# Attention score step on the tensor engine: matmuls on the partner head's rows added beside the first score block

A Trainium2 kernel in raw Bass, reviewed for correctness before it was run.

## The reference

~~~python
import math
import jax, jax.numpy as jnp
from jax import lax
import numpy as np
D_MODEL = 1024
BATCH = 1
SEQ = 512
DEPTH = 2
HEAD_DIM = 64
A_GROUPS = ((128, 1), (512, 4), (2048, 16))
A_HEADS_PER_GROUP = 4
A_N_GROUPS = len(A_GROUPS)
A_WIDTH = A_N_GROUPS * A_HEADS_PER_GROUP * HEAD_DIM
A_OUT = A_HEADS_PER_GROUP * HEAD_DIM
BLK = 128
B_CHUNK = 128
B_GROUPS = 4
B_WIDTH = 512
B_GROUP_DIM = B_WIDTH // B_GROUPS
C_WINDOWS = (2, 4, 8, 16)
C_GROUPS = len(C_WINDOWS)
C_WIDTH = 512
C_GROUP_DIM = C_WIDTH // C_GROUPS
N_BRANCH = 3
D_FF = 2816
EPS = 1e-6
Q_OFF = 0
K_OFF = Q_OFF + A_WIDTH
V_OFF = K_OFF + A_WIDTH
UB_OFF = V_OFF + A_WIDTH
VB_OFF = UB_OFF + B_WIDTH
C_OFF = VB_OFF + B_WIDTH
G_OFF = C_OFF + C_WIDTH
IN_WIDTH = G_OFF + N_BRANCH * D_MODEL
kernel_name = "hybrid_dilated_gmlp_pool_macaron"
def rms_norm(x, g):
    xf = x.astype(jnp.float32)
    y = xf * lax.rsqrt(jnp.mean(xf * xf, axis=-1, keepdims=True) + EPS)
    return (y * g.astype(jnp.float32)).astype(x.dtype)
def layer_norm(x, g, b):
    xf = x.astype(jnp.float32)
    mu = jnp.mean(xf, axis=-1, keepdims=True)
    xc = xf - mu
    y = xc * lax.rsqrt(jnp.mean(xc * xc, axis=-1, keepdims=True) + EPS)
    return (y * g.astype(jnp.float32) + b.astype(jnp.float32)).astype(x.dtype)
def swiglu(h, w_gate, w_up, w_down):
    return (jax.nn.silu(h @ w_gate) * (h @ w_up)) @ w_down
def dilated_window_attention(q, k, v, window, dil):
    Bn, S, H, Dh = q.shape
    span = window // dil
    unit = dil * BLK
    S_pad = -(-S // unit) * unit
    L = S_pad // dil
    nb = L // BLK
    def to_strided(t):
        t = jnp.pad(t, ((0, 0), (0, S_pad - S), (0, 0), (0, 0)))
        t = t.reshape(Bn, L, dil, H, Dh).transpose(0, 2, 3, 1, 4)
        return t.reshape(Bn, dil, H, nb, BLK, Dh)
    qs, ks, vs = to_strided(q), to_strided(k), to_strided(v)
    prev = lambda t: jnp.pad(t, ((0, 0), (0, 0), (0, 0), (1, 0), (0, 0), (0, 0)))[:, :, :, :-1]
    kb = jnp.concatenate([prev(ks), ks], axis=4)
    vb = jnp.concatenate([prev(vs), vs], axis=4)
    qi = jnp.arange(BLK)[:, None] + BLK
    kj = jnp.arange(2 * BLK)[None, :]
    dist = qi - kj
    band = (dist >= 0) & (dist <= span)
    blk = jnp.arange(nb)[:, None, None]
    valid = band[None] & ~((blk == 0) & (kj[None] < BLK))
    scale = 1.0 / math.sqrt(Dh)
    s = jnp.einsum('brhnqc,brhnkc->brhnqk', qs, kb,
                   preferred_element_type=jnp.float32) * scale
    s = jnp.where(valid, s, -1e30)
    m = jnp.max(s, axis=-1, keepdims=True)
    p = jnp.exp(s - m)
    l = jnp.sum(p, axis=-1, keepdims=True)
    o = jnp.einsum('brhnqk,brhnkc->brhnqc', p, vb.astype(jnp.float32)) / l
    lse = (m + jnp.log(l))[..., 0]
    o = o.reshape(Bn, dil, H, L, Dh).transpose(0, 3, 1, 2, 4).reshape(Bn, S_pad, H, Dh)[:, :S]
    lse = lse.reshape(Bn, dil, H, L).transpose(0, 3, 1, 2).reshape(Bn, S_pad, H)[:, :S]
    return o, lse
def dilated_attention_mixture(q, k, v):
    outs, lses = [], []
    for g, (window, dil) in enumerate(A_GROUPS):
        o, lse = dilated_window_attention(q[:, :, g], k[:, :, g], v[:, :, g], window, dil)
        outs.append(o)
        lses.append(lse)
    w = jax.nn.softmax(jnp.stack(lses, axis=0), axis=0)
    o = jnp.sum(w[..., None] * jnp.stack(outs, axis=0), axis=0)
    Bn, S = o.shape[:2]
    return o.reshape(Bn, S, A_OUT).astype(q.dtype)
def spatial_gating(u, v, w_s, b_s, ln_g, ln_b):
    v = layer_norm(v, ln_g, ln_b)
    Bn, S, _ = v.shape
    nc = S // B_CHUNK
    vc = v.reshape(Bn, nc, B_CHUNK, B_GROUPS, B_GROUP_DIM)
    causal = jnp.tril(jnp.ones((B_CHUNK, B_CHUNK), dtype=bool))
    w = jnp.where(causal[None], w_s, 0.0).astype(v.dtype)
    mixed = jnp.einsum('gts,bnsgc->bntgc', w, vc) + b_s.T[None, None, :, :, None]
    return u * mixed.reshape(Bn, S, B_WIDTH)
def multiscale_pool(xc, w_c, scale_c):
    Bn, S, _ = xc.shape
    xg = xc.reshape(Bn, S, C_GROUPS, C_GROUP_DIM).astype(jnp.float32)
    cs = jnp.cumsum(xg, axis=1)
    t1 = jnp.arange(1, S + 1, dtype=jnp.float32)
    pooled = []
    for gi, w in enumerate(C_WINDOWS):
        c = cs[:, :, gi]
        shifted = jnp.pad(c, ((0, 0), (w, 0), (0, 0)))[:, :S]
        cnt = jnp.minimum(t1, float(w))[None, :, None]
        pooled.append((c - shifted) / cnt - xg[:, :, gi])
    pooled = jnp.stack(pooled, axis=2)
    y = jnp.einsum('bsgc,gcd->bsgd', pooled, w_c.astype(jnp.float32)) * scale_c.astype(jnp.float32)
    return y.reshape(Bn, S, C_WIDTH).astype(xc.dtype)
def setup_inputs(seed: int = 0) -> dict:
    key = jax.random.key(seed)
    ks = jax.random.split(key, 32)
    f32 = jnp.float32
    nrm = lambda k, shape, fan_in: jax.random.normal(k, shape, f32) * (fan_in ** -0.5)
    gain = lambda k, shape: 1.0 + 0.05 * jax.random.normal(k, shape, f32)
    small = lambda k, shape: 0.01 * jax.random.normal(k, shape, f32)
    L = DEPTH
    return {
        "x": jax.random.normal(ks[0], (BATCH, SEQ, D_MODEL), f32),
        "ffn1_norm": gain(ks[1], (L, D_MODEL)),
        "ffn1_w_gate": nrm(ks[2], (L, D_MODEL, D_FF), D_MODEL),
        "ffn1_w_up": nrm(ks[3], (L, D_MODEL, D_FF), D_MODEL),
        "ffn1_w_down": nrm(ks[4], (L, D_FF, D_MODEL), D_FF),
        "mix_norm": gain(ks[5], (L, D_MODEL)),
        "w_in": nrm(ks[6], (L, D_MODEL, IN_WIDTH), D_MODEL),
        "b_gate": small(ks[7], (L, N_BRANCH * D_MODEL)),
        "b_ln_g": gain(ks[8], (L, B_WIDTH)),
        "b_ln_b": small(ks[9], (L, B_WIDTH)),
        "b_w_s": nrm(ks[10], (L, B_GROUPS, B_CHUNK, B_CHUNK), B_CHUNK),
        "b_b_s": gain(ks[11], (L, B_GROUPS, B_CHUNK)),
        "c_w": nrm(ks[12], (L, C_GROUPS, C_GROUP_DIM, C_GROUP_DIM), C_GROUP_DIM),
        "c_scale": gain(ks[13], (L, C_GROUPS, C_GROUP_DIM)),
        "w_proj_a": nrm(ks[14], (L, A_OUT, D_MODEL), A_OUT),
        "w_proj_b": nrm(ks[15], (L, B_WIDTH, D_MODEL), B_WIDTH),
        "w_proj_c": nrm(ks[16], (L, C_WIDTH, D_MODEL), C_WIDTH),
        "w_out": nrm(ks[17], (L, D_MODEL, D_MODEL), D_MODEL),
        "ffn2_norm": gain(ks[18], (L, D_MODEL)),
        "ffn2_w_gate": nrm(ks[19], (L, D_MODEL, D_FF), D_MODEL),
        "ffn2_w_up": nrm(ks[20], (L, D_MODEL, D_FF), D_MODEL),
        "ffn2_w_down": nrm(ks[21], (L, D_FF, D_MODEL), D_FF),
        "final_norm": gain(ks[22], (D_MODEL,)),
    }
def reference(x, ffn1_norm, ffn1_w_gate, ffn1_w_up, ffn1_w_down, mix_norm, w_in, b_gate,
              b_ln_g, b_ln_b, b_w_s, b_b_s, c_w, c_scale, w_proj_a, w_proj_b, w_proj_c,
              w_out, ffn2_norm, ffn2_w_gate, ffn2_w_up, ffn2_w_down, final_norm):
    Bn, S, D = x.shape
    for i in range(DEPTH):
        x = x + 0.5 * swiglu(rms_norm(x, ffn1_norm[i]), ffn1_w_gate[i], ffn1_w_up[i], ffn1_w_down[i])
        h = rms_norm(x, mix_norm[i])
        z = h @ w_in[i]
        qkv_shape = (Bn, S, A_N_GROUPS, A_HEADS_PER_GROUP, HEAD_DIM)
        q = z[..., Q_OFF:K_OFF].reshape(qkv_shape)
        k = z[..., K_OFF:V_OFF].reshape(qkv_shape)
        v = z[..., V_OFF:UB_OFF].reshape(qkv_shape)
        y_a = dilated_attention_mixture(q, k, v)
        uv = jax.nn.gelu(z[..., UB_OFF:C_OFF], approximate=False)
        y_b = spatial_gating(uv[..., :B_WIDTH], uv[..., B_WIDTH:], b_w_s[i], b_b_s[i],
                             b_ln_g[i], b_ln_b[i])
        y_c = multiscale_pool(z[..., C_OFF:G_OFF], c_w[i], c_scale[i])
        gates = jax.nn.sigmoid(z[..., G_OFF:] + b_gate[i]).reshape(Bn, S, N_BRANCH, D)
        merged = (gates[:, :, 0] * (y_a @ w_proj_a[i])
                  + gates[:, :, 1] * (y_b @ w_proj_b[i])
                  + gates[:, :, 2] * (y_c @ w_proj_c[i]))
        x = x + merged @ w_out[i]
        x = x + 0.5 * swiglu(rms_norm(x, ffn2_norm[i]), ffn2_w_gate[i], ffn2_w_up[i], ffn2_w_down[i])
    return rms_norm(x, final_norm)
_drawn_inputs = setup_inputs
def setup_inputs(seed=0):
    import zlib
    import numpy as np
    out = dict(_drawn_inputs(seed))
    spreads = {}
    factors = {'b_gate': 8.0,
     'b_ln_g': 4.196,
     'b_ln_b': 31.628,
     'b_b_s': 2.793,
     'c_scale': 2.969,
     'ffn2_norm': 3.483}
    for name, (base, spread) in spreads.items():
        noise = np.random.default_rng([zlib.crc32(name.encode()), seed]).standard_normal(out[name].shape)
        drawn = base * np.exp(spread * noise) if base else spread * noise
        out[name] = __import__('jax').numpy.asarray(drawn.astype(out[name].dtype))
    for name, factor in factors.items():
        out[name] = (out[name] * factor).astype(out[name].dtype)
    return out
~~~

## The kernel before

This version passed the check below.

Parts that the change does not touch are left out, as marked.

~~~python
from contextlib import ExitStack, contextmanager
import concourse.bass as bass
from concourse import mybir
F32 = mybir.dt.float32
F32R = mybir.dt.float32r
BF16 = mybir.dt.bfloat16
I32 = mybir.dt.int32
ALU = mybir.AluOpType
ACT = mybir.ActivationFunctionType
P = 128
EPS = 1e-6
HEAD_DIM = 64
HEADS = 4
GROUPS = 3
WINDOW0 = 128
RES = 4
CHUNK = 128
POOL_WINDOWS = (2, 4, 8, 16)
PAD = 16
MASKED = -1e30
UNIT_K = 8
UNIT_N = 256
# ... lines 23 to 46 left out
def trunk(nc, x, ffn1_norm, ffn1_w_gate, ffn1_w_up, ffn1_w_down, mix_norm, w_in, b_gate, b_ln_g,
          b_ln_b, b_w_s, b_b_s, c_w, c_scale, w_proj_a, w_proj_b, w_proj_c, w_out, ffn2_norm,
          ffn2_w_gate, ffn2_w_up, ffn2_w_down, final_norm, out):
    DEPTH, D, FF = ffn1_w_gate.shape
    S = x.shape[1]
    KD = D // P
    KF = FF // P
    FF_UNITS = FF // UNIT_N
    D_PAIRS = D // UNIT_N
    TILES = S // P
    A_OUT = HEADS * HEAD_DIM
    A_WIDTH = GROUPS * A_OUT
    BW = b_ln_g.shape[1]
    KA, KB = A_OUT // P, BW // P
    Q_OFF, K_OFF, V_OFF = 0, A_WIDTH, 2 * A_WIDTH
    UB_OFF = 3 * A_WIDTH
    VB_OFF, C_OFF, G_OFF = UB_OFF + BW, UB_OFF + 2 * BW, UB_OFF + 3 * BW
    ATT = HEADS * RES
    KEYS = S + 2 * P
    QK_UNITS = ((0, 1), (2, 3), (4, 5))
    UNITS_PER_LAYER = 2 * (2 * FF_UNITS + D_PAIRS * 3) + 6 + GROUPS + 7 + 6 * D_PAIRS + D_PAIRS
    EV0, EV1 = 47, 47
    DOWN_K = [(k, min(k + UNIT_K, KF)) for k in range(0, KF, UNIT_K)]
    assert (S, D, TILES, RES, KD) == (4 * P, 8 * P, 4, 4, 8) and len(DOWN_K) == 3 and UNITS_PER_LAYER % 2 == 0
    assert FF % UNIT_N == 0 and D_PAIRS == 4 and BW == 2 * UNIT_N == S
    with ExitStack() as ctx:
# ... lines 73 to 75 left out
        KB_ = 1024
# ... lines 77 to 91 left out
        M = 118 * KB_
# ... lines 93 to 106 left out
        CP = PAD + S
# ... lines 108 to 134 left out
        T_FINAL = DEPTH * KD
        T_MIX = T_FINAL + KD
        T_FFN2 = T_MIX + DEPTH * KD
        T_BGATE = T_FFN2 + DEPTH * KD
        T_CSCALE = T_BGATE + DEPTH * 3 * KD
        N_VEC = T_CSCALE + DEPTH * KB
        assert N_VEC <= P
        TABLE_AT = 2 * S - P
        psum = [ctx.enter_context(nc.psum_tensor(f"psum{s}", [P, 2 * S], F32)) for s in range(2)]
        side = [ctx.enter_context(nc.psum_tensor(f"side{s}", [P, 2 * S], F32)) for s in range(2)]
        def sem(name):
            return ctx.enter_context(nc.semaphore(name))
# ... lines 147 to 198 left out
        SLOTS = 18
        MASK_STEPS = 1 + P // RES + (RES - 1) + 3 * RES
        OUT_DVE = ((0, 0, D), (2, 0, D), (3, 0, D // 2))
        OUT_ACT = ((1, 0, D), (3, D // 2, D))
        OUT_BANKS = (2, 1, 0, 1)
        def attended(s):
            if s in (0, 9) or not 0 < s < SLOTS:
                return None
            return s - 1 if s < 9 else s - 2
        def pair(t, d, n=2 * S):
            return t[:, bass.ds(d * (2 * S), n)]
        @block.sync
        def _(sp):
            counts = dict(split_made=Count())
            row = 0
            for vec in (ffn1_norm, final_norm, mix_norm, ffn2_norm, b_gate, c_scale):
                if len(vec.shape) == 1:
                    src = vec.rearrange("(k p) -> k p", p=P)
                elif len(vec.shape) == 2:
                    src = vec.rearrange("l (k p) -> (l k) p", p=P)
                else:
                    src = vec.rearrange("l k p -> (l k) p")
                sp.dma_start(vectors[row:row + src.shape[0], :], src).then_inc(vectors_loaded, 16)
# ... lines 222 to 231 left out
            load.slot = 0
            def view(w, layer, col, n, k0=0, k1=None):
                src = w[bass.ds(layer, 1)].rearrange("a (k p) n -> p (a k) n", p=P)
                return src[:, k0:k1 or src.shape[1], bass.ds(col, n)]
            def load_ffn(layer, w_gate, w_up, w_down):
                with rounds(sp, FF_UNITS, counts, split_made=2) as i:
# ... lines 238 to 243 left out
            with rounds(sp, DEPTH, counts, split_made=UNITS_PER_LAYER) as layer:
# ... lines 245 to 250 left out
                for jp in range(2):
                    for a in QK_UNITS:
                        views = [view(w_in, layer, (Q_OFF if c < GROUPS else K_OFF) + (c % GROUPS) * A_OUT + jp * P, P)
                                 for c in a]
                        if jp == 0 and a == QK_UNITS[2]:
                            load(views[0:1])
                            load(views[1:2])
                        else:
                            load(views)
                def load_merge(col):
                    for g in range(3):
                        load([view(w_in, layer, G_OFF + g * D + col, UNIT_N)])
                    for w in (w_proj_a, w_proj_b, w_proj_c):
                        load([view(w, layer, col, UNIT_N)])
                load_merge(0)
                with rounds(sp, D_PAIRS - 1, counts, split_made=6) as i:
# ... lines 267 to 276 left out
        def _(pool):
# ... lines 278 to 311 left out
            for layer in range(DEPTH):
                pool.wait_ge(side_evacuated[1], 4 + layer * 3)
                nc.gpsimd.affine_select(out=w_sT[:, :], in_=w_sT[:, :], compare_op=ALU.is_ge, fill=0.0, base=0,
                                        pattern=[[0, KB], [1, CHUNK]], channel_multiplier=-1).then_inc(w_sT_made, 1)
        @block.tensor
        def _(pe):
            counts = {k: Count() for k in ("ev0", "ev1", "sv0", "sv1", "h", "acc", "act", "w_sT", "pooled",
# ... lines 319 to 324 left out
            def begin_side(s):
                pe.wait_ge(side_evacuated[s], counts[f"sv{s}"].next())
                return side[s]
            def unit():
                pe.wait_ge(split_made, counts["unit"].next())
# ... lines 330 to 332 left out
            def columns(dst, w, x_hi, x_lo, ks, first, last, x_k0=0, need=None):
# ... lines 334 to 337 left out
                for c, k in order:
                    o = dst[:, c * S:(c + 1) * S]
                    if c == 0 and need:
                        need(k)
                    if True:
                        a = slice(k * UNIT_N + c * P, k * UNIT_N + (c + 1) * P)
                        b = slice((x_k0 + k) * S, (x_k0 + k + 1) * S)
                        for n, (l, r) in enumerate(((whi, x_hi), (whi, x_lo), (wlo, x_hi))):
                            mm = nc.tensor.matmul(o, l[:, a], r[:, b], start=first and k == ks[0] and n == 0,
                                                  stop=last and k == ks[-1] and n == 2)
                return mm
            def part(dst, w, x_hi, x_lo, q0, q1):
                whi, wlo = w
                for q in range(q0, q1):
                    c, k, n = q // (3 * KD), q // 3 % KD, q % 3
                    l, r = ((whi, x_hi), (whi, x_lo), (wlo, x_hi))[n]
                    mm = nc.tensor.matmul(dst[:, c * S:(c + 1) * S], l[:, k * UNIT_N + c * P:k * UNIT_N + (c + 1) * P],
                                          r[:, k * S:(k + 1) * S], start=(k == 0 and n == 0), stop=(k == KD - 1 and n == 2))
                return mm
            def one_column(o, w):
                whi, wlo = w
                for k in range(KD):
                    for n, (l, r) in enumerate(((whi, h_hi), (whi, h_lo), (wlo, h_hi))):
                        mm = nc.tensor.matmul(o, l[:, k * P:(k + 1) * P], r[:, k * S:(k + 1) * S],
                                              start=(k == 0 and n == 0), stop=(k == KD - 1 and n == 2))
                return mm
# ... lines 364 to 366 left out
            def norm_sums(by_token):
                pe.wait_ge(acc_ready, counts["acc"].next(1 + D_PAIRS))
                o = begin_side(0)
                for c in range(2):
                    mm = nc.tensor.matmul(o[:, 0:S], ones[:, :], acc[:, c * S:(c + 1) * S], start=(c == 0), stop=(c == 1))
                if by_token:
                    mm = token_sums(o, S)
                mm.then_inc(side_done[0], 1)
            def token_sums(o, at_col, n=2 * TILES):
                for t in range(n):
                    for c in range(2):
                        a = acc[:, c * S:(c + 1) * S]
                        a = a[:, t * P:(t + 1) * P] if t < TILES else \
                            a.rearrange("p (i r) -> p r i", r=RES)[:, t - TILES, :]
                        mm = nc.tensor.matmul(o[:, at_col + t:at_col + t + 1], a, ones[:, 0:1], start=(c == 0), stop=(c == 1))
                return mm
            def ffn():
                o = begin(0)
                columns(o, unit(), h_hi, h_lo, range(KD), True, True, need=need_h).then_inc(unit_done, 1)
                norm_sums(False)
                o = begin(1)
                columns(o, unit(), h_hi, h_lo, range(KD), True, True).then_inc(unit_done, 1)
                with rounds(pe, FF_UNITS - 1, counts, unit=2, ev0=1, ev1=1):
                    for s in range(2):
                        o = begin(s)
                        columns(o, unit(), h_hi, h_lo, range(KD), True, True).then_inc(unit_done, 1)
                counts["act"].next(FF_UNITS)
                with rounds(pe, D_PAIRS // 2, counts, unit=2 * len(DOWN_K), ev0=1, ev1=1):
# ... lines 395 to 402 left out
            for t in range(TILES):
                pe.wait_ge(x_loaded[t], 16)
                for k in range(KD):
                    if t == 1 and k == KD - 1:
                        pe.wait_ge(side_evacuated[1], counts["sv1"].next())
                    col = (k % 2) * S + t * P
                    mm = nc.tensor.transpose(outs[k // 2][:, col:col + P], x_in[:, t * D + k * P:t * D + (k + 1) * P],
                                             ident[:, :])
                    if t == TILES - 1 and k % 2 == 1:
                        mm.then_inc(turned, 1)
                if t == 0:
                    pe.wait_ge(vectors_loaded, 16 * 6)
                    nc.tensor.transpose(side[1][:, TABLE_AT:TABLE_AT + N_VEC], vectors[0:N_VEC, :],
                                        ident[0:N_VEC, 0:N_VEC]).then_inc(side_done[1], 1)
            with rounds(pe, DEPTH, counts, unit=UNITS_PER_LAYER, ev0=EV0, ev1=EV1,
# ... lines 418 to 420 left out
                o = begin(0)
                columns(o, unit(), h_hi, h_lo, range(KD), True, True, need=need_h).then_inc(unit_done, 1)
                norm_sums(True)
                pe.wait_ge(head_made, counts["head"].now(1))
                pe.wait_ge(params_loaded, 16 * 5 + layer * (16 * 5))
                o = begin_side(1)
                for g in range(KB):
                    mm = nc.tensor.transpose(o[:, g * P:(g + 1) * P], w_s[:, g * P:(g + 1) * P], ident[:, :])
                mm.then_inc(side_done[1], 1)
                o = begin(1)
                columns(o, unit(), h_hi, h_lo, range(KD), True, True).then_inc(unit_done, 1)
                def pool_out(s):
                    pe.wait_ge(pooled, counts["pooled"].next(2))
                    o = begin_side(s)
                    for c in range(2):
                        g = 2 * s + c
                        mm = nc.tensor.matmul(o[:, c * S:(c + 1) * S], cw[:, g * P:(g + 1) * P],
                                              c_pad[:, g * CP + PAD:(g + 1) * CP], start=True, stop=True)
                    mm.then_inc(side_done[s], 1)
                for u in range(2):
                    o = begin(u)
                    columns(o, unit(), h_hi, h_lo, range(KD), True, True).then_inc(unit_done, 1)
                    pool_out(u)
                def rows(s, n, x_of):
                    o = begin(s)
                    whi, wlo = unit()
                    for t in range(TILES):
                        d = o[:, t * UNIT_N:t * UNIT_N + n]
                        for k in range(KD):
                            b = slice(k * n, (k + 1) * n)
                            for m, (l, r) in enumerate(((h_hi, whi), (h_lo, whi), (h_hi, wlo))):
                                mm = nc.tensor.matmul(d, x_of(l[:, k * S:(k + 1) * S], t), r[:, b],
                                                      start=(k == 0 and m == 0), stop=(k == KD - 1 and m == 2))
                    mm.then_inc(unit_done, 1)
                natural = lambda a, t: a[:, t * P:(t + 1) * P]
                residue = lambda a, t: a.rearrange("p (i r) -> p r i", r=RES)[:, t, :]
                for u in range(2):
                    rows(u, UNIT_N, natural)
                for u in range(GROUPS):
                    rows(u % 2, UNIT_N, residue)
                    if u > 0:
                        s = u - 1
                        if u == 1:
                            pe.wait_ge(w_sT_made, counts["w_sT"].next())
                            pe.wait_ge(vb_ready, counts["vb"].next())
                        o = begin_side(s)
                        for c in range(2):
                            g = 2 * s + c
                            for t in range(TILES):
                                mm = nc.tensor.matmul(o[:, c * S + t * P:c * S + (t + 1) * P],
                                                      vb[:, t * BW + g * P:t * BW + (g + 1) * P],
                                                      w_sT[:, g * P:(g + 1) * P], start=True, stop=True)
                        mm.then_inc(side_done[s], 1)
                for s in (1, 0):
                    columns(begin(s), unit(), h_hi, h_lo, range(KD), True, True).then_inc(unit_done, 1)
                o = begin(1)
                for c in range(2):
                    one_column(o[:, c * S:(c + 1) * S], unit()).then_inc(unit_done, 1)
                def scores(n):
                    j, r = divmod(n, RES)
                    rows_ = slice((j % 2) * HEAD_DIM, (j % 2 + 1) * HEAD_DIM)
                    t = qk[j // 2]
                    o = begin_side(0)
                    col = 0
                    for g in range(GROUPS):
                        q, k = g * S + r * P, (GROUPS + g) * S
                        keys = t[rows_, k:k + S] if g == 0 else t[rows_, k + r * P:k + (r + 1) * P]
                        width = S if g == 0 else P
                        mm = nc.tensor.matmul(o[:, col:col + width], t[rows_, q:q + P], keys, start=True, stop=True)
                        col += width
                    mm.then_inc(side_done[0], 1)
                def transposes(n):
                    pe.wait_ge(p_made, counts["p"].next())
                    pe.wait_ge(head_made, counts["head"].next())
                    for c in range(KEYS // P):
                        mm = nc.tensor.transpose(side[1][:, c * P:(c + 1) * P], p_tile[n % 2][:, c * P:(c + 1) * P], ident[:, :])
                    mm.then_inc(pT_written, 1)
                def values(n):
                    j, r = divmod(n, RES)
                    pe.wait_ge(pT_made, counts["pT"].next())
                    out_rows = slice((j % 2) * HEAD_DIM, (j % 2 + 1) * HEAD_DIM)
                    o = side[1][out_rows, KEYS:KEYS + P]
                    for c in range(KEYS // P):
                        g, t = (0, c) if c < TILES else (c - TILES + 1, r)
                        col = t * A_WIDTH + g * A_OUT + j * HEAD_DIM
                        mm = nc.tensor.matmul(o, v[:, col:col + HEAD_DIM], pT[:, c * P:(c + 1) * P],
                                              start=(c == 0), stop=(c == KEYS // P - 1))
                    mm.then_inc(head_done, 1)
                pair_of = (0, 1, 0, 1, 0, 1)
                STEP = 3 * 2 * KD // 6
                for s in range(SLOTS):
                    m, third = divmod(s, 3)
                    this, after = attended(s), attended(s + 1)
                    if third == 0:
                        o = begin(pair_of[m])
                        w = unit()
                    if this is not None and after is not None:
                        scores(after)
                    start, end = 2 * STEP * third, 2 * STEP * (third + 1)
                    before, between = (STEP, STEP) if s < SLOTS - 1 else (STEP // 2, STEP - 2)
                    part(o, w, h_hi, h_lo, start, start + before)
                    if this is None:
                        if s == 0:
                            pe.wait_ge(side_evacuated[1], counts["sv1"].now(1))
                        pe.wait_ge(evacuated[1 - pair_of[m]], counts[f"ev{1 - pair_of[m]}"].now(1))
                        scores(after)
                    else:
                        transposes(this)
                    mm = part(o, w, h_hi, h_lo, start + before, start + before + between)
                    if third == 2 and s < SLOTS - 1:
                        mm.then_inc(unit_done, 1)
                    if this is not None:
                        values(this)
                part(o, w, h_hi, h_lo, start + before + between, end).then_inc(unit_done, 1)
                def project():
                    columns(begin(0), unit(), ya_hi, ya_lo, range(KA), True, True).then_inc(unit_done, 1)
                    columns(begin(1), unit(), yb_hi, yb_lo, range(KB), True, True).then_inc(unit_done, 1)
                    columns(begin(0), unit(), yc_hi, yc_lo, range(KB), True, True).then_inc(unit_done, 1)
                pe.wait_ge(head_made, counts["head"].now(1))
                pe.wait_ge(y_ready, counts["y"].next(2))
                project()
                with rounds(pe, D_PAIRS - 1, counts, unit=6, ev0=3, ev1=3):
                    for s in (1, 0, 1):
                        columns(begin(s), unit(), h_hi, h_lo, range(KD), True, True).then_inc(unit_done, 1)
                    project()
                counts["merged"].next(D_PAIRS)
                def need_merged(k):
                    if k % 2 == 0:
                        pe.wait_ge(merged_ready, counts["merged"].now(k // 2 + 1 - D_PAIRS))
                for s in OUT_BANKS:
                    o = begin(s) if s < 2 else begin_side(0)
                    columns(o, unit(), m_hi, m_lo, range(KD), True, True, need=need_merged).then_inc(unit_done, 1)
                ffn()
            def turn(t, k0, k1):
                o = (side + psum)[t]
                for k in range(k0, k1):
                    for m, h in enumerate((h_hi, h_lo)):
                        mm = nc.tensor.matmul(o[:, k * P:(k + 1) * P], h[:, k * S + t * P:k * S + (t + 1) * P],
                                              ident_r[:, :], start=(m == 0), stop=(m == 1))
                return mm
            pe.wait_ge(ident_r_made, 1)
            pe.wait_ge(h_ready, counts["h"].next(D_PAIRS - 1))
            for t in range(TILES - 1):
                begin_side(t) if t < 2 else begin(0)
                turn(t, 0, KD - 2)
            pe.wait_ge(acc_ready, counts["acc"].next(1 + D_PAIRS))
# ... lines 567 to 573 left out
        def _(act):
# ... lines 575 to 584 left out
            def taken(s):
                if s < 2:
                    act.wait_ge(evacuated[s], counts[f"ev{s}"].next())
                else:
                    act.wait_ge(side_evacuated[s - 2], counts[f"se{s - 2}"].next())
            def input_hi(gain, d):
# ... lines 591 to 611 left out
            def ffn(layer, gain, last):
# ... lines 613 to 622 left out
                def inner_hi(i):
                    act.wait_ge(act_made, counts["act"].next())
                    nc.scalar.activation(pair(act_hi, i), us[:, :], ACT.Copy).then_inc(act_hi_made, 1)
                inner(True)
                inner_hi(0)
                with rounds(act, FF_UNITS - 2, counts, unit=2, raw0=16, raw1=16, ev0=1, ev1=1, act=1) as i:
# ... lines 629 to 632 left out
                for d in range(D_PAIRS):
                    for n in range(3):
                        end = d == D_PAIRS - 1 and n == 2
                        if end and last:
                            with act.If(layer < DEPTH - 1):
                                split()
                        else:
                            split(UNIT_K if end else widths[(n + 1) % 3])
                        counts["unit"].next()
                    residual(gain, d, d % 2)
            for t in range(TILES):
                act.dma_start(x_in[:, t * D:(t + 1) * D], x[0, t * P:(t + 1) * P, :]).then_inc(x_loaded[t], 16)
            act.wait_ge(side_done[1], counts["sd1"].next())
            nc.scalar.activation(table[:, 0:N_VEC], side[1][:, TABLE_AT:TABLE_AT + N_VEC],
                                 ACT.Copy).then_inc(side_evacuated[1], 1)
            act.wait_ge(side_evacuated[1], counts["se1"].next())
            for d in range(D_PAIRS):
                taken(d)
                input_hi(T_FFN1, d)
                if d == 0:
                    split()
                else:
                    square(d - 1, squares[d - 1])
            square(D_PAIRS - 1, squares[D_PAIRS - 1])
            with rounds(act, DEPTH, counts, unit=UNITS_PER_LAYER, raw0=8 * UNITS_PER_LAYER + 16 * 2,
# ... lines 658 to 670 left out
                act.wait_ge(side_done[1], counts["sd1"].next())
                nc.scalar.activation(w_sT[:, :], side[1][:, 0:KB * P], ACT.Copy).then_inc(side_evacuated[1], 1)
                step()
                counts["ev1"].next()
                def pool_hi(s):
# ... lines 676 to 678 left out
                    for c in range(2):
                        g = 2 * s + c
                        mm = nc.scalar.activation(yc_hi[:, g * S:(g + 1) * S], side[s][:, c * S:(c + 1) * S], ACT.Copy,
                                                  scale=table[:, bass.ds(T_CSCALE + layer * KB + g, 1)])
                    mm.then_inc(yc_hi_made, 1)
# ... lines 684 to 703 left out
                for u in range(GROUPS):
                    step(parts=1 if u < GROUPS - 1 else 2)
                    act.wait_ge(unit_done, counts["unit"].now(2))
                    for t in range(TILES):
# ... lines 708 to 725 left out
                def head_hi(n):
                    j, r = divmod(n, RES)
                    rows_ = slice((j % 2) * HEAD_DIM, (j % 2 + 1) * HEAD_DIM)
                    act.wait_ge(head_done, counts["head"].next())
                    dst = ya_hi[rows_, (j // 2) * S:(j // 2 + 1) * S].rearrange("p (i r) -> p r i", r=RES)[:, r, :]
                    nc.scalar.activation(dst, side[1][rows_, KEYS:KEYS + P],
                                         ACT.Copy).then_inc(ya_hi_made, 1)
                def sigmoids(g, s, col):
                    act.wait_ge(evacuated[s], counts[f"ev{s}"].next())
                    for c in range(2):
                        mm = nc.scalar.activation(gate[g][:, c * S:(c + 1) * S], gate[g][:, c * S:(c + 1) * S], ACT.Sigmoid,
                                                  bias=table[:, bass.ds(col + (g * KD + c), 1)])
                    mm.then_inc(gate_made, 1)
                def exponential(n):
# ... lines 740 to 744 left out
                for s in range(SLOTS):
# ... lines 746 to 758 left out
                    if attended(s) is not None:
                        act.wait_ge(pT_written, counts["pT_written"].next())
                        nc.scalar.activation(pT[:, :], side[1][:, 0:KEYS], ACT.Copy).then_inc(pT_made, 1)
                    if attended(s + 1) is not None and not (third == 1 and m > 3):
                        exponential(attended(s + 1))
                head_hi(ATT - 1)
                counts["unit"].next()
                def project(d, col):
                    step(KB)
                    sigmoids(2, 1, col)
                    step(KB)
                    step()
# ... lines 771 to 775 left out
                with rounds(act, D_PAIRS - 1, counts, unit=6, raw0=48, raw1=48, ev0=3, ev1=3, merged=1) as i:
                    col = bias_col + i * 2 + 2
                    for g in range(3):
                        step(KA if g == 2 else UNIT_K)
                        if g < 2:
                            sigmoids(g, 1 - g % 2, col)
                    project(i + 1, col)
                for d, s in enumerate(OUT_BANKS):
                    step()
                    residual(layer * KD + T_FFN2, d, s)
                ffn(layer, layer * KD + (T_FFN1 + KD), True)
            act.wait_ge(evacuated[1], counts["ev1"].next())
            nc.scalar.activation(norm_cols, norm_cols, ACT.Sqrt).then_inc(std_made, 1)
            act.wait_ge(rstd_made, 1 + 3 * DEPTH)
            for n, (t, c0, c1) in enumerate(OUT_ACT):
                act.wait_ge(turned, D_PAIRS + t + 1)
                nc.scalar.activation(x_out[:, t * D + c0:t * D + c1], (side + psum)[t][:, c0:c1], ACT.Copy,
                                     scale=norm_cols[:, t:t + 1]).then_inc(out_made[1], 1)
                act.wait_ge(out_made[1], n + 1)
                act.dma_start(out[0, t * P:(t + 1) * P, c0:c1], x_out[:, t * D + c0:t * D + c1]).then_inc(stored, 16)
        @block.vector
        def _(dve):
# ... lines 798 to 808 left out
            def split(k=UNIT_K, n=UNIT_N):
                s = slot[0]
                slot[0] = 1 - s
                dve.wait_ge(hi_made, counts["hi"].next())
                a = slice(0, k * n)
                nc.vector.tensor_tensor(w_lo[s][:, a], raw[s][:, a], w_hi[s][:, a].bitcast(F32),
                                        ALU.subtract).then_inc(split_made, 1)
# ... lines 816 to 832 left out
            def take(scale, d, s):
                x_, src = pair(xT, d), (psum + side)[s][:, :]
                if scale is None:
                    i_ = nc.vector.tensor_copy(x_, src)
                else:
                    i_ = nc.vector.scalar_tensor_tensor(x_, src, scale, x_, ALU.mult, ALU.add)
                if s < 2:
                    v_ = evac(s, i_)
                    dve.wait_ge(evacuated[s], v_)
                else:
                    v_ = side_out(s - 2, i_)
                    dve.wait_ge(side_evacuated[s - 2], v_)
# ... lines 845 to 859 left out
            def inverse_root(by_token):
                dve.wait_ge(side_done[0], counts["side0"].next())
                if by_token:
                    nc.vector.tensor_scalar(norm_cols, side[0][:, S:S + 2 * TILES], 1.0 / D, EPS, ALU.mult, ALU.add)
                side_out(0, nc.vector.tensor_scalar(rstd[:, :], side[0][:, 0:S], 1.0 / D, EPS, ALU.mult, ALU.add))
                dve.wait_ge(std_made, counts["std"].next())
                if by_token:
# ... lines 867 to 869 left out
            def ffn(layer, gain, last):
                def inner(i, first=False, k_next=UNIT_K):
# ... lines 872 to 882 left out
                    nc.vector.tensor_tensor(pair(act_lo, i), us[:, :], pair(act_hi, i).bitcast(F32),
                                            ALU.subtract).then_inc(act_ready, 1)
                inner(0, True)
                with rounds(dve, FF_UNITS - 2, counts, unit=2, hi=2, ev0=1, ev1=1, silu=1, act_hi=1) as i:
                    inner(i + 1)
# ... lines 888 to 890 left out
                for d in range(D_PAIRS):
                    for n in range(3):
                        end = d == D_PAIRS - 1 and n == 2
                        if end and last:
                            with dve.If(layer < DEPTH - 1):
                                split()
                        else:
                            split(UNIT_K if end else widths[(n + 1) % 3])
                        if n == 2:
                            done()
                        else:
                            counts["unit"].next()
                    residual(0.5, gain, d, d % 2)
# ... lines 904 to 930 left out
            with rounds(dve, DEPTH, counts, unit=UNITS_PER_LAYER, hi=UNITS_PER_LAYER, ev0=EV0, ev1=EV1, step=chained,
# ... lines 932 to 949 left out
                def yc_lo_part(s):
                    dve.wait_ge(yc_hi_made, counts["yc_hi"].next())
                    for c in range(2):
                        g = 2 * s + c
                        i_ = nc.vector.scalar_tensor_tensor(yc_lo[:, g * S:(g + 1) * S], side[s][:, c * S:(c + 1) * S],
                                                            table[:, bass.ds(T_CSCALE + layer * KB + g, 1)],
                                                            yc_hi[:, g * S:(g + 1) * S].bitcast(F32), ALU.mult, ALU.subtract)
                    side_out(s, i_)
                for u in range(2):
                    if u == 0:
                        split()
                        inverse_root(True)
                        for i in range(4):
                            nc.vector.memset(c_pad[:, i * CP:i * CP + PAD], 0.0)
# ... lines 964 to 972 left out
                for u in range(2):
# ... lines 974 to 980 left out
                    yc_lo_part(u)
                    counts[f"side{u}"].next()
                for u in range(2):
                    split()
# ... lines 985 to 1009 left out
                def gating(s):
                    dve.wait_ge(side_done[s], counts[f"side{s}"].next())
                    if s == 0:
                        dve.wait_ge(gelu_made, counts["gelu"].next(2))
                    g4 = gs[:, :].rearrange("p (g b t) -> p g b t", g=2, t=CHUNK)
                    v_ = side_out(s, nc.vector.tensor_tensor(
                        g4, side[s][:, :].rearrange("p (g b t) -> p g b t", g=2, t=CHUNK),
                        bias_s[:, 2 * s * CHUNK:2 * (s + 1) * CHUNK].rearrange("p (g t) -> p g t", t=CHUNK)
                        .unsqueeze(2).broadcast_to([P, 2, TILES, CHUNK]), ALU.add))
# ... lines 1019 to 1032 left out
                def take_qk(jp, chunk, s, c):
                    d_ = qk[jp][:, chunk * S:(chunk + 1) * S].rearrange("p (r i) -> p i r", r=RES)
                    s_ = psum[s][:, c * S:(c + 1) * S].rearrange("p (i r) -> p i r", r=RES)
                    return nc.vector.scalar_tensor_tensor(d_, s_, HEAD_DIM ** -0.5 if chunk < GROUPS else 1.0, rstd_i,
                                                          ALU.mult, ALU.mult)
                step()
# ... lines 1039 to 1048 left out
                def head_lo(n):
                    j, r = divmod(n, RES)
                    rows_ = slice((j % 2) * HEAD_DIM, (j % 2 + 1) * HEAD_DIM)
                    dve.wait_ge(ya_hi_made, counts["head"].next())
                    a = slice((j // 2) * S, (j // 2 + 1) * S)
                    nc.vector.tensor_tensor(ya_lo[rows_, a].rearrange("p (i r) -> p r i", r=RES)[:, r, :],
                                            side[1][rows_, KEYS:KEYS + P],
                                            ya_hi[rows_, a].rearrange("p (i r) -> p r i", r=RES)[:, r, :].bitcast(F32),
                                            ALU.subtract).then_inc(head_made, 1)
                def score_max(n):
                    dve.wait_ge(side_done[0], counts["side0"].next())
                    b = slice(n % 2, n % 2 + 1)
                    r = n % RES
                    nc.vector.memset(small[:, 126:127], 0.0)
                    v_ = side_out(0, nc.vector.tensor_tensor_reduce(
                        p_tile[n % 2][:, :], side[0][:, 0:KEYS], masks[:, r * KEYS:(r + 1) * KEYS],
                        1.0, 3 * MASKED, ALU.add, ALU.max, row_max[:, b]))
                    dve.wait_ge(side_evacuated[0], v_)
                    nc.vector.tensor_scalar(neg_max[:, b], row_max[:, b], -1.0, None, ALU.mult).then_inc(neg_max_made, 1)
                def normalise(n):
                    b = slice(n % 2, n % 2 + 1)
                    dve.wait_ge(exp_made, counts["exp"].next())
                    chain(nc.vector.reciprocal(row_inv[:, b], row_sum[:, b]))
# ... lines 1072 to 1076 left out
                def take_unit(m):
                    done()
                    if m < 3:
                        a = QK_UNITS[m]
                        take_qk(1, a[0], m % 2, 0)
                        evac(m % 2, take_qk(1, a[1], m % 2, 1))
                    else:
                        take_gate(m - 3, m % 2)
                for s in range(SLOTS):
# ... lines 1086 to 1092 left out
                    if third == 0:
                        split(UNIT_K if m < 5 else KA)
                        if m > 0 and attended(s) is not None:
                            take_unit(m - 1)
# ... lines 1097 to 1119 left out
                with rounds(dve, D_PAIRS - 1, counts, unit=6, hi=6, ev0=3, ev1=3, step=1, gate=3, merged=1) as i:
                    for g in range(3):
                        step(KA if g == 2 else UNIT_K)
                        if g == 0:
                            dve.wait_ge(merged_ready, counts["merged"].now())
# ... lines 1125 to 1127 left out
                for d, s in enumerate(OUT_BANKS):
                    step()
                    residual(1.0, layer * KD + T_FFN2, d, s)
                ffn(layer, layer * KD + (T_FFN1 + KD), True)
            dve.wait_ge(sums_made, 1)
            evac(1, nc.vector.tensor_scalar(norm_cols[:, 0:TILES], psum[1][:, 0:TILES], 1.0 / D, EPS, ALU.mult, ALU.add))
# ... lines 1134 to 1136 left out
            for t, c0, c1 in OUT_DVE:
                dve.wait_ge(turned, D_PAIRS + t + 1)
                nc.vector.tensor_scalar(x_out[:, t * D + c0:t * D + c1], (side + psum)[t][:, c0:c1], norm_cols[:, t:t + 1],
                                        None, ALU.mult).then_inc(out_made[0], 1)
_INS = ["x", "ffn1_norm", "ffn1_w_gate", "ffn1_w_up", "ffn1_w_down", "mix_norm", "w_in", "b_gate", "b_ln_g",
        "b_ln_b", "b_w_s", "b_b_s", "c_w", "c_scale", "w_proj_a", "w_proj_b", "w_proj_c", "w_out", "ffn2_norm",
        "ffn2_w_gate", "ffn2_w_up", "ffn2_w_down", "final_norm"]
def kernel(**inputs):
# ... lines 1145 to 1150 left out
    for name in _INS:
        a = _np.ascontiguousarray(inputs[name])
        arrays[f"in_{name}_dram"] = a
        args.append(nc.dram_tensor(f"in_{name}_dram", a.shape, _mybir.dt.from_np(a.dtype), kind="ExternalInput").ap())
    shape = inputs["x"].shape
    out = nc.dram_tensor("out_0_dram", shape, _mybir.dt.float32, kind="ExternalOutput").ap()
# ... lines 1157 to 1160 left out
~~~

## The change

Each `qk` tile holds two heads, one on partitions 0-63 and one on 64-127, so a score matmul uses only half of the array's rows. For the first score block of each layer, the change issues the partner head's score matmuls next to the existing ones, on the other 64 rows and into the idle `side[1]`. The two heads' matmuls then use disjoint row groups and different PSUM banks. The regular pipeline still produces and consumes every score as before, and the transposes of head 0 later overwrite the added results.

~~~diff
--- before.py
+++ after.py
@@ -485,8 +485,12 @@
                     for g in range(GROUPS):
                         q, k = g * S + r * P, (GROUPS + g) * S
                         keys = t[rows_, k:k + S] if g == 0 else t[rows_, k + r * P:k + (r + 1) * P]
                         width = S if g == 0 else P
+                        rows2 = slice((1 - j % 2) * HEAD_DIM, (2 - j % 2) * HEAD_DIM)
+                        keys2 = t[rows2, k:k + S] if g == 0 else t[rows2, k + r * P:k + (r + 1) * P]
+                        if n == 0:
+                            nc.tensor.matmul(side[1][:, col:col + width], t[rows2, q:q + P], keys2, start=True, stop=True)
                         mm = nc.tensor.matmul(o[:, col:col + width], t[rows_, q:q + P], keys, start=True, stop=True)
                         col += width
                     mm.then_inc(side_done[0], 1)
                 def transposes(n):
~~~

## The check

The check is the build for the chip, then a run in the instruction-level simulator with its race detector on. The run must end, and the outputs must be finite and agree with the reference within bounds. The ways it can end:

A. it passes
B. a data race: two accesses to the same memory (SBUF, PSUM or DRAM) that nothing orders, a PSUM bank conflict among them
C. a semaphore race: a wait that different increments can meet, or an increment or clear that is not ordered with a wait and can change what the wait sees
D. deadlock or hang: instructions wait on each other for ever, whether the build finds the cycle, the simulator stops, or the run times out
E. NaN or inf turns up in an output or on the way
F. wrong values: finite, but they differ from the reference by more than the check allows
G. a read of memory that was never written or still holds another tile's data, or an access out of bounds
H. the build refuses the kernel: no space, an operand or instruction that the hardware rules do not allow, or a check of the builder such as low-precision accumulation
I. the chip stops the program with an error

## The review, before the run

**What runs.** `n == 0` holds once per layer trip. `attended(1)` is 0, so `scores(0)` is called from slot `s = 0`, in the `this is None` branch. There j = 0 and r = 0, so `rows_` is 0:64 and `rows2` is 64:128. Three extra matmuls write `side[1]` columns 0:512, 512:640 and 640:768. For other n, `rows2` and `keys2` only build unused views, all in bounds.

**`side[1]`, earlier readers (the riskiest place).** The new writes do not go through `begin_side(1)`. Slot 0 does, however, execute `pe.wait_ge(side_evacuated[1], counts["sv1"].now(1))` before `scores(after)`.
- In layer 0, the increments of `side_evacuated[1]` are: the start-up DVE memset 1, table 2, `take` of d = 3 gives 3, `w_sT` copy 4, `yc_lo_part(1)` 5, `gating(1)` 6.
- PE's `next()` calls use 1 at the `begin_side(1)` in `outs`, 2 at the x transposes, then 3, 4 and 5 at the layer's three `begin_side(1)` calls. `now(1)` is therefore 6, the increment attached to the DVE read in `gating(1)`.
- Each later layer adds three to both sides.
- The previous layer's head reads of `side[1]` were closed by `pe.wait_ge(head_made, counts["head"].now(1))`.

The write therefore comes after every earlier reader.

**`side[1]`, later users.** The next writer is `transposes(0)` on the same engine, after `p_made`. That wait depends on `side_done[0]`, which the last ordinary matmul of `scores(0)` raises. All three extras precede that matmul in PE order. The transposes cover columns 0:768 (`KEYS` = 512 + 256), exactly the range the extras touched. ACT reads only after `pT_written`. No reader sees the discarded scores.

**PSUM banks.** `side[1]` is 1024 fp32 columns, two banks; 0:512 and 512:768 do not straddle a bank. The Trainium skill's PSUM page warns about different row tiles writing one bank and quadrant together. Here row tile 64 writes only `side[1]` and row tile 0 writes only `side[0]`. The two extras sharing the second bank of `side[1]` use the same row tile.

**Accumulation state.** Each extra has `start=True, stop=True`, so it clears bits only in `side[1]`. The open group of `part` is in `psum[0]`. The `values` group in `side[1]` columns 768:896 opens later with `start=(c == 0)`. Transposes already overwrote banks with set bits from the mixing matmuls, so nothing new accumulates.

**Operands.** `take_qk` writes `qk[jp][:, ...]`, all 128 partitions in one instruction, so rows 64:128 are ready exactly when rows 0:64 are. `begin(0)` and the wait on `evacuated[1 - pair_of[m]]` cover the last chunks. All are projected, finite data. Overwriting of `qk[0]` in the next layer remains ordered after these reads, since later PE matmuls of heads 0 and 1 read the same tile.

**Hardware rules.** Contraction of 64 from partition 64 with a 128-partition output is the shape odd heads already use in `scores(4)` onward. Both operands start at partition 64, and widths of 512 and 128 already occur.

**Semaphores.** No increment or wait is added. `mm` is still the ordinary matmul when `mm.then_inc(side_done[0], 1)` runs, because the extra's result is not bound to `mm`. Counts over both layers are unchanged, and no cycle is introduced.

**Numerics.** The discarded scores reach no output; the path to `p_tile`, `pT` and `ya` is unchanged.

**Least trust.** The unsignalled write to `side[1]` deserves the least trust. It relies on the pre-existing slot-0 wait being placed before `scores(after)`, which the code shows, and on in-order PE completion, which the kernel already relies on for the g = 0 and g = 1 score matmuls.

Chances: A 92%, B 4%, C 0.5%, D 0.5%, E 0.5%, F 1%, G 0.5%, H 0.8%, I 0.2%.

Forecast: A

## The result

The version passed the check.

## An earlier try

An earlier version of this change failed with a data race:

~~~text
PsumBankConflict: PSUM bank conflict (core 0): PE WRITE(side0) and the earlier PE WRITE(side0) both use PSUM bank 4, partitions 0-31, and nothing orders them: the earlier instruction is PE instruction #2486 and engine PE is only synchronized with PE instructions through #2477. PSUM collision: two Tensor Engine matmuls from different row tiles (stationary operands at SBUF partitions 64 and 0, tiling mode 64x128) write the same PSUM bank quadrant (partitions 0-127 and 0-127) without ordering. The PE array runs different row tiles of one tiling mode concurrently; on trn2 this is NRT error 1004 (PSUM_COLLISION) at 4 or more fp32 columns per matmul and silently wrong sums at 1-2 columns. Order the two with a semaphore wait, or put them on different banks. (neuron-cc's scheduler fences such pairs, in a pass concourse does not run; Tile serializes the accesses to each PSUM bank.)
[cut]
~~~

From that version to this one:

~~~diff
--- before.py
+++ after.py
@@ -482,19 +482,20 @@
                     t = qk[j // 2]
                     o = begin_side(0)
                     col = 0
                     for g in range(GROUPS):
                         q, k = g * S + r * P, (GROUPS + g) * S
                         keys = t[rows_, k:k + S] if g == 0 else t[rows_, k + r * P:k + (r + 1) * P]
                         width = S if g == 0 else P
                         rows2 = slice((1 - j % 2) * HEAD_DIM, (2 - j % 2) * HEAD_DIM)
                         keys2 = t[rows2, k:k + S] if g == 0 else t[rows2, k + r * P:k + (r + 1) * P]
-                        nc.tensor.matmul(o[:, col:col + width], t[rows2, q:q + P], keys2, start=True, stop=True)
+                        if n == 0:
+                            nc.tensor.matmul(side[1][:, col:col + width], t[rows2, q:q + P], keys2, start=True, stop=True)
                         mm = nc.tensor.matmul(o[:, col:col + width], t[rows_, q:q + P], keys, start=True, stop=True)
                         col += width
                     mm.then_inc(side_done[0], 1)
                 def transposes(n):
                     pe.wait_ge(p_made, counts["p"].next())
                     pe.wait_ge(head_made, counts["head"].next())
                     for c in range(KEYS // P):
                         mm = nc.tensor.transpose(side[1][:, c * P:(c + 1) * P], p_tile[n % 2][:, c * P:(c + 1) * P], ident[:, :])
                     mm.then_inc(pT_written, 1)
~~~

## Why

**Row tiles and banks.** The added matmul takes its stationary operand from `t[rows2, q:q + P]`, the ordinary one from `t[rows_, q:q + P]`. At `n == 0` these start at partitions 64 and 0, so the two belong to different row tiles. The Trainium skill's page "PSUM — Partial Sum Buffer" says that unordered writes of different row tiles into one bank and quadrant collide.

The earlier try decides this point. It wrote both into `o[:, col:col + width]`, and the tool refused: "two Tensor Engine matmuls from different row tiles (stationary operands at SBUF partitions 64 and 0, tiling mode 64x128) write the same PSUM bank quadrant". Program order on one engine did not count as an order there.

The new version writes to `side[1][:, col:col + width]` while the ordinary matmul keeps `o`, which is `side[0]`. The column ranges are 0:512, 512:640 and 640:768. The last two share a bank, but both extras in it come from the same row tile.

**Readers of `side[1]` before the extras.** The extras call no `begin_side(1)`. They run only from slot 0, just after `pe.wait_ge(side_evacuated[1], counts["sv1"].now(1))`. PE has used values 1 to 5 in layer 0 before this wait:
- one `next()` in the x transposes;
- four from `begin_side(1)`, for `outs`, the `w_s` transposes, `pool_out(1)` and the mixing matmuls.

The wait is therefore for 6. The increments are a DVE memset at start-up, the table copy, `take` with d = 3, the `w_sT` copy, `yc_lo_part(1)` and `gating(1)`, so the sixth is the DVE read in `gating(1)`. Each layer adds three on both sides.

**Users of `side[1]` after the extras.** The next writer is `transposes(0)`, behind `pe.wait_ge(p_made, counts["p"].next())`. The probabilities it waits for come from `score_max(0)`, which waits for `side_done[0]`. The last ordinary matmul of `scores(0)` raises that semaphore, after all three extras. The six transposes cover columns 0:768, the whole range the extras wrote, and ACT copies `side[1][:, 0:KEYS]` only after `pT_written`. The discarded scores are never read.

**Operands.** `take_qk` writes `qk[jp][:, ...]`, all 128 partitions at once, so both heads' rows become ready together. The waits that cover the ordinary operands cover the added ones too.

**Signals.** The extra's return value is not bound to `mm`. `mm.then_inc(side_done[0], 1)` still belongs to the ordinary matmul, and no count changes.

**Slips that would have broken it.** Sending the extra to `o` is the earlier try, and it failed.

Dropping `if n == 0:` while keeping `side[1]` is not run. In slot 2, `scores(2)` would write columns 512:768, in the bank whose columns 768:896 `head_hi(0)` and `head_lo(0)` read. PE waits for `head_made` only later, in `transposes(1)`. Whether the wait in `begin_side(0)` would cover those reads depends on DVE order in lines left out.

Issuing the extras before the slot-0 wait would leave their order against the read in `gating(1)` to other waits, and the printed lines do not show whether one of those covers it. That is not run either.

**Not settled.** The repair changed the destination and added the guard together. The runs show that both together pass, and that writing the same bank fails. They do not show whether the guard is needed by itself.

## On a chip

No run on a chip is shown. That separate banks avoid the row-tile collision rests on the skill's PSUM page and on the tool message, which names different banks as a remedy; whether the extra matmuls change the timing is shown by nothing here.

## The review in hindsight

The review was right. The deciding step was "Here row tile 64 writes only `side[1]` and row tile 0 writes only `side[0]`", checked against the row-tile rule. That is the hazard on which the earlier try failed.

The second strong step was counting `side_evacuated[1]` to 6 at the slot-0 wait, which closed the missing `begin_side(1)`.

The trust in "in-order PE completion" holds for what the review used it for: the last ordinary matmul raises `side_done[0]` after the three extras, so the wait on `p_made` orders the extras before the transposes. It cannot by itself keep two row tiles apart in one bank: the earlier try's two matmuls were also in program order on PE and still conflicted. Separate banks do that work.

"Transposes already overwrote banks with set bits from the mixing matmuls" covers fewer columns than it may seem to. Those matmuls all use `start=True`, and by the skill's PSUM page each such start clears the whole bank's bits on the quadrants written, so only the last matmul's columns in each bank keep theirs. A better ground is in the version before the change: there, transposes of later heads land on columns that earlier transposes wrote, and the check passed.

## What to carry to other kernels

When a matmul is added on another part of the partition range, compare the start partitions of the stationary operands of neighbouring matmuls and the PSUM banks they write. Different row tiles of one tiling mode that write the same PSUM bank quadrant need a semaphore wait or an explicit drain between them, or different banks; program order on the tensor engine is not enough. When a write borrows an idle PSUM tensor without its own wait, count the last semaphore value waited for and name the read it closes. Then check that the next writer covers the borrowed range before anyone reads it.
